# A change to a kernel

A Trainium2 kernel in Tile for eight cores. Each change is traced through the code before it is run; then its result is given, and at the end why.

## The inputs

From the reference program:

~~~python
D_MODEL = 1024
BATCH = 1
SEQ = 512
DEPTH = 1
GRID_W = 64
CTX_LEN = 256
EPS = 1e-6
MLA_HEADS = 8
MLA_NOPE = 64
MLA_ROPE = 32
MLA_V_HEAD = 64
MLA_Q_LORA = 384
MLA_KV_LORA = 256
MLA_WIDTH = MLA_HEADS * MLA_V_HEAD
MLA_SCALE = (MLA_NOPE + MLA_ROPE) ** -0.5
ROPE_AXIS_DIM = MLA_ROPE // 2
ROPE_THETA = 10000.0
Q_BLOCK = 128
GLA_HEADS = 4
GLA_HEAD_K = 128
GLA_HEAD_V = 128
GLA_KEY = GLA_HEADS * GLA_HEAD_K
GLA_VALUE = GLA_HEADS * GLA_HEAD_V
GLA_QSCALE = GLA_HEAD_K ** -0.5
GATE_RANK = 16
GATE_NORM = 16.0
GLA_CHUNK = 64
D_FF = 2816
CONV_W = 3
IN_SPLITS = (MLA_Q_LORA, MLA_KV_LORA, MLA_ROPE, GLA_KEY, GLA_KEY, GLA_VALUE, GLA_VALUE, 2 * GATE_RANK, 2 * D_MODEL)
IN_COLS = sum(IN_SPLITS)
kernel_name = "hybrid_mla_gla_convglu_dit"
~~~

The reference program's inputs, by name, type and shape, before any split over the cores:

~~~text
x: bfloat16 [1, 512, 1024]
c: bfloat16 [1, 1024]
ctx: bfloat16 [1, 256, 1024]
c_ctx: bfloat16 [1024]
w_ada: bfloat16 [1, 1024, 6144]
b_ada: bfloat16 [1, 6144]
norm1_g: bfloat16 [1, 1024]
w_in: bfloat16 [1, 1024, 4800]
q_norm_g: bfloat16 [1, 384]
w_uq: bfloat16 [1, 384, 768]
kv_norm_g: bfloat16 [1, 256]
w_ukv: bfloat16 [1, 256, 1024]
gla_w_decay: bfloat16 [1, 2, 16, 512]
gla_b_decay: bfloat16 [1, 2, 512]
gla_norm_g: bfloat16 [1, 128]
w_br_mla: bfloat16 [1, 512, 1024]
w_br_gla: bfloat16 [1, 512, 1024]
w_out: bfloat16 [1, 1024, 1024]
norm2_g: bfloat16 [1, 1024]
w_up: bfloat16 [1, 1024, 5632]
conv_w: bfloat16 [1, 3, 3, 2816]
conv_b: bfloat16 [1, 2816]
w_down: bfloat16 [1, 2816, 1024]
final_g: bfloat16 [1024]
~~~

## The kernel

This version passes the check below. Parts that the changes do not touch are left out, as marked.

~~~python
import numpy as np
import ml_dtypes
from concourse import mybir
import concourse.bass as bass
BF = mybir.dt.bfloat16
F32 = mybir.dt.float32
FR = mybir.dt.float32r
ACT = mybir.ActivationFunctionType
ALU = mybir.AluOpType
AX = mybir.AxisListType
# ... lines 11 to 17 stand in the diff
    return {}
def _bf(a):
    return np.asarray(a, dtype=np.float32).astype(ml_dtypes.bfloat16)
def _consts():
    ident = np.eye(128, dtype=np.float32)
    blk = np.kron(np.eye(2), np.ones((64, 64)))
    per_dir = []
    s = np.arange(128)
    for d in range(2):
# ... lines 27 to 29 left out
        swap = ident
        tot = np.zeros((128, 2))
        tot[:64, 0] = 1
        tot[64:, 1] = 1
        par = np.zeros((128, 2))
        par[:, d] = 1
        per_dir.append(np.concatenate([L / 16, U / 16, L, swap, tot / 16, par], axis=1))
    cdir = _bf(np.stack(per_dir))
    t = np.arange(512)
    row, col = (t // 64).astype(np.float64), (t % 64).astype(np.float64)
    inv = 10000.0 ** (-np.arange(0, 16, 2) / 16.0)
    ar, ac = row[:, None] * inv, col[:, None] * inv
    ang = np.concatenate([ar, ar, ac, ac], axis=1)
    tq = np.concatenate([np.cos(ang).T, np.sin(ang).T], axis=0)
    tk = np.zeros((8, 64, 96))
    for r in range(8):
        tk[r, :, :64] = tq[:, 64 * r:64 * r + 64]
        tk[r, :32, 64:] = 1.0
    return _bf(ident), cdir, tq.astype(np.float32), tk.astype(np.float32)
def kernel(tc, ins, outs):
    nc = tc.nc
    out = outs[0]
    V, S, P, T, SY = nc.vector, nc.scalar, nc.gpsimd, nc.tensor, nc.sync
    ident_np, cdir_np, tq_np, tk_np = _consts()
    ident_d = nc.inline_tensor(ident_np, name="c_ident")
    cdir_d = nc.inline_tensor(cdir_np, name="c_dir")
    tq_d = nc.inline_tensor(tq_np, name="c_tq")
# ... lines 57 to 62 stand in the diff
    x, ctx = ins["x"][0], ins["ctx"][0]
    w_in, w_ada = ins["w_in"][0], ins["w_ada"][0]
    from contextlib import ExitStack
    with ExitStack() as es:
        sb = es.enter_context(tc.sbuf_pool(name="sb", bufs=1))
        wk = es.enter_context(tc.sbuf_pool(name="wk", bufs=2))
# ... lines 69 to 78 stand in the diff
            keep = name in PERSIST or pools["cur"] is None
            return (sb if keep else pools["cur"]).tile(list(shape), dt, name=name, tag=ALIAS.get(name, name))
        SYNC = mybir.DependencyInfo(mybir.DependencyClass.Sync, mybir.DependencyReason.DATA)
        def after(inst, name):
            tc.add_manual_dep(inst.ins, name, SYNC, reason="queue order")
        chain = []
        def ld(dst, src, depth=0, eng=None):
            i = (eng or SY).dma_start(out=dst, in_=src)
            if depth and len(chain) >= depth:
                after(i, chain[-depth].ins.name)
            chain.append(i)
            return i
        wada_v = w_ada.rearrange("(p k) c -> p k c", k=8)
# ... lines 92 to 98 stand in the diff
        ld(brow[:, 0:256], ins["b_ada"][:, bass.ds(pid * 256, 256)], eng=S)
        xo = T_([96, 1024], "xo")
# ... lines 101 to 107 stand in the diff
        vof = {}
# ... lines 109 to 130 stand in the diff
        ld(wgl[:], win_v[:, :, bass.ds(dr * 16 + 2720, 16)], DEP)
        ld(wkv[:, :, 0:128], win_v[:, :, bass.ds(gh * 128 + 1184, 128)], DEP)
        ld(wq[:], win_v[:, :, bass.ds(gh * 128 + 672, 128)], DEP)
        wdec = T_([17, 128], "wdec")
        ld(wdec[0:16, :], ins["gla_w_decay"][0][bass.ds(dr, 1), :, bass.ds(gh * 128, 128)].rearrange("a r c -> (a r) c"), DEP)
        ld(wdec[16:17, :], ins["gla_b_decay"][0][bass.ds(dr, 1), bass.ds(gh * 128, 128)], DEP)
        cdir = T_([128, 516], "cdir")
        ld(cdir[:], cdir_d[bass.ds(dr, 1), :, :].rearrange("a p c -> p (a c)"), DEP)
        Lc, Uc, Mk = (cdir[:, i * 128:(i + 1) * 128] for i in range(3))
        tot, par = cdir[:, 512:514], cdir[:, 514:516]
        ld(wkv[:, :, 128:256], win_v[:, :, bass.ds(gh * 128 + 1696, 128)], DEP)
        wuq = T_([128, 3, 128], "wuq")
        ld(wuq[:, :, 0:96], ins["w_uq"][0].rearrange("(k p) c -> p k c", p=128)[:, :, bass.ds(pid * 96, 96)], DEP)
        wuk = T_([128, 2, 128], "wuk")
        ld(wuk[:], ins["w_ukv"][0].rearrange("(k p) c -> p k c", p=128)[:, :, bass.ds(pid * 128, 128)], DEP)
        tq = T_([128, 512], "tq", F32)
        ld(tq[64:128, :], tq_d[:, :], DEP)
        wgt = T_([128, 3, 8, 128], "wgt")
        for g, c0 in enumerate((pid * 128 + 2752, pid * 128 + 3776, gh * 128 + 2208)):
            ld(wgt[:, g, :, :], win_v[:, :, bass.ds(c0, 128)], DEP)
        cw = T_([10, 352], "cw")
        ld(cw[0:9, :], ins["conv_w"][0].rearrange("a b c -> (a b) c")[:, bass.ds(pid * 352, 352)], DEP)
        ld(cw[9:10, :], ins["conv_b"][:, bass.ds(pid * 352, 352)], DEP)
        ld(brow[:, 256:768], ins["b_ada"][:, bass.ds(pid * 512 + 2048, 512)], DEP)
        wa2 = T_([128, 8, 512], "wa2")
        for q in range(2):
            ld(wa2[:, q * 4:q * 4 + 4, :], wada_v[:, q * 4:q * 4 + 4, bass.ds(pid * 512 + 2048, 512)], DEP)
        wbg = T_([128, 4, 1024], "wbg")
        wbm = T_([128, 4, 1024], "wbm")
        wo = T_([128, 8, 1024], "wo")
        for t, nm, nk in ((wbg, "w_br_gla", 4), (wbm, "w_br_mla", 4), (wo, "w_out", 8)):
            v = ins[nm][0].rearrange("(k p) c -> p k c", p=128)
            for q in range(0, nk, 2):
                ld(t[:, q:q + 2, :], v[:, q:q + 2, :], DEP)
        wup_v = ins["w_up"][0].rearrange("(k p) c -> p k c", p=128)
        wug = T_([128, 8, 352], "wug")
        wuv = T_([128, 8, 352], "wuv")
        for t, c0 in ((wug, 2816), (wuv, 0)):
            for q in range(2):
                ld(t[:, q * 4:q * 4 + 4, :], wup_v[:, q * 4:q * 4 + 4, bass.ds(pid * 352 + c0, 352)], DEP)
        wd = T_([128, 3, 1024], "wd")
# ... lines 172 to 177 stand in the diff
        epst = sb.tile([128, 1], F32, name="epst")
        V.memset(epst[:], EPS)
        def rsqrt(dst, src, n=128):
            S.activation(dst, src, ACT.Ln, bias=epst[0:n, :])
            S.activation(dst, dst, ACT.Exp, scale=-0.5)
        e = T_([128, 16], "silu_e", F32)
        cv = cvec[:].rearrange("p c k -> p (c k)")
        V.tensor_scalar(e[:], cv, -80.0, None, ALU.max)
        S.activation(e[:], e[:], ACT.Exp, scale=-1.0)
        V.tensor_scalar(e[:], e[:], 1.0, None, ALU.add)
        V.reciprocal(e[:], e[:])
        sc = T_([128, 2, 8], "sc")
        V.tensor_tensor(sc[:].rearrange("p c k -> p (c k)"), cv, e[:], ALU.mult)
        def mod_part(name, w, nblk, boff):
            pm = mm(f"pm_{name}", (128, nblk, 2))
# ... lines 193 to 197 left out
        def bcast(dst, src, pattern, kind):
            with tc.collective(replica_groups=G8, shared_outs=[dst], sems=1) as cc:
                (rs,) = cc.sems
                inc = cc.remote_dma_broadcast_einops(dst, src, remote_sem=rs, **{kind: pattern})
                cc.wait_inc(rs, inc, acquire=[dst])
# ... lines 203 to 220 left out
        vec = T_([128, 30], "vec", F32)
        V.tensor_copy(vec[:], pv[:])
        def vcol(nm):
            o, n = vof[nm]
            return vec[:, o:o + n]
# ... lines 226 to 234 left out
        xT = T_([128, 512], "xT")
        S.copy(xT[:], pxo[:])
        m1v = mod1[:].rearrange("p r (b c) -> p (r b) c", c=2)
        g1 = T_([128, 2, 8], "g1", F32)
        sh1 = T_([128, 2, 8], "sh1", F32)
# ... lines 240 to 252 left out
        def xstat(j0):
            for j in (j0, j0 + 1):
                junk = wk.tile([128, 1024], BF, name="junk", tag="junk", bufs=2)
                if j % 2:
                    V.scalar_tensor_tensor(junk[:], xt[j], 1.0 / 1024.0, xt[j], ALU.mult, ALU.mult, accum_out=ssq[:, j:j + 1])
                else:
                    S.activation(junk[:], xt[j], ACT.Square, scale=1.0 / 32.0, accum_out=ssq[:, j:j + 1])
            rsqrt(rs[:, j0:j0 + 2], ssq[:, j0:j0 + 2])
            for j in (j0, j0 + 1):
                V.tensor_scalar(xt[j], xt[j], rs[:, j:j + 1], None, ALU.mult)
        xstat(4)
        plr = mm("plr", (128, 480))
        for b in (3, 4, 5, 0, 1, 2):
            n = 64 if b < 3 else 96
            of = b * 64 if b < 3 else 192 + (b - 3) * 96
# ... lines 268 to 273 stand in the diff
        pss = mm("pss", (128, 160))
        for b in range(2):
# ... lines 276 to 281 stand in the diff
        kvs = T_([128, 3, 96], "kvs")
        P.memset(kvs[:, 2, :], 0.0)
        t1 = T_([128, 96], "t1", F32)
        t2 = T_([128, 96], "t2", F32)
# ... lines 286 to 291 stand in the diff
            V.scalar_tensor_tensor(qs[:, b, :], plr[:, b * 64:b * 64 + 64], vcol("q_norm_g")[:, b:b + 1], rlr[:, 0:64], ALU.mult, ALU.mult)
        kvg = T_([128, 3, 8, 96], "kvg")
# ... lines 294 to 371 stand in the diff
            P.tensor_scalar(wt[:, :, a, 0, :], wr[:, :, a, 1, :], -1.0, None, ALU.mult)
            P.tensor_copy(wt[:, :, a, 1, :], wr[:, :, a, 0, :])
        wvp = T_([128, 2, 128], "wvp")
        parf = T_([128, 2], "parf", F32)
        P.tensor_copy(parf[:], par)
        for k in range(2):
            for a in range(2):
                P.tensor_scalar(wvp[:, k, a * 64:(a + 1) * 64], wuk[:, k, 64:128], parf[:, a:a + 1], None, ALU.mult)
# ... lines 380 to 385 stand in the diff
        for k in range(3):
            T.matmul(pqq[:], wuq[:, k, :], qf[:, k, :], start=(k == 0), stop=(k == 2))
        S.copy(qa[0:64, :], pqq[0:64, :])
        u1 = T_([128, 512], "u1", F32)
        u2 = T_([128, 512], "u2", F32)
# ... lines 391 to 438 stand in the diff
            for i in range(3):
                for k in range(2):
                    T.matmul(pvv[:, i, :], kvf[:, k, (j0 + i) * 128:(j0 + i + 1) * 128], wvp[:, k, :], start=(k == 0), stop=(k == 1))
            S.copy(vp[:, j0:j0 + 3, :], pvv[:])
        puc = mm("puc", (128, 4, 128))
        pul = wide("pul", (128, 8, 128))
        for i in range(2):
            T.matmul(puc[:, 2 * i:2 * i + 2, :], kd[:, 4 + i, :], v2[:, i, :, :], start=True, stop=True)
        for c in range(2):
            h = slice(c * 64, c * 64 + 64)
            for j in range(4):
                T.matmul(pul[:, c * 4 + j, :], kd[h, j, :], vk[h, j, 128:256], start=True, stop=True)
        sth = T_([128, 8, 128], "sth", FR)
# ... lines 452 to 457 left out
        V.tensor_copy(st[:, 0, :], puc[:, bass.ds(dyn(0, 4), 1), :].rearrange("p a f -> p (a f)"))
        prev = st[:, 0, :]
        for i in range(1, 4):
            nxt = st[:, i % 2, :] if i < 3 else sth[:, bass.ds(dyn(0, 8), 1), :].rearrange("p a f -> p (a f)")
            V.scalar_tensor_tensor(nxt, prev, dec[:, bass.ds(dyn(i, 4) + 8, 1)], puc[:, bass.ds(dyn(i, 4), 1), :].rearrange("p a f -> p (a f)"), ALU.mult, ALU.add)
            prev = nxt
        for i in range(7):
# ... lines 465 to 532 stand in the diff
        ms2 = T_([128, 4], "ms2", F32)
        V.tensor_copy(ms2[:], pm2[:, :, 0])
        mod2 = T_([128, 8, 4], "mod2", F32)
# ... lines 536 to 648 stand in the diff
~~~

## The check

Each version is built for the chip and then run in the instruction-level simulator with its race detector on. The run must end, and the outputs must be finite and agree with the reference within bounds. A version can fail by a data race, a semaphore race, a deadlock, NaN or inf, wrong values, a read of memory that it has not written, or a refusal by the build. The simulator fills memory that was never written with NaN and refuses most reads of bytes that still belong to an earlier tile. Tile gives a tile its slot at its first write; tiles of one tag take their slots in the order in which the code first writes them, while other ready work may be reordered; a deadlock over slots is found when the kernel is built. The race detector takes semaphore waits and drains, with what follows from them, as order. Queue order serves between TensorE's matmuls and transposes, except in the row-tile case below; on another engine it does not order a compute instruction's write after an earlier compute instruction's read, whatever the distance. It also counts as data races, when nothing orders them, two engines on one PSUM bank and 32-partition quadrant, reads included; two matmuls from different row tiles of one tiling mode into one bank and quadrant; and two Pool instructions in which different Q7 cores both read or both write the same 16 partitions, the cores being counted from each operand's start partition. A wait on an engine's compute instruction covers its earlier compute instructions. Most reads of SBUF or PSUM bytes last written under another tensor's name are refused, padding included.

## Change 1, to the kernel above

~~~diff
--- before.py
+++ after.py
@@ -11,7 +11,7 @@
 G8 = [list(range(8))]
 EPS = 1e-6
 PERSIST = set(
-    "ident vrow xo wbm wbg wo cw cwT ones sc brow wa2 vec gr_ mlr gtr wug wuv wd xT".split()
+    "ident vrow xo wbm wbg wo cw cwT ones sc brow wa2 vec gr_ mlr gtr wug wuv wd xT gfb".split()
 )
 ALIAS = {"u1": "eb", "u2": "en"}
 def input_shard_spec():
@@ -57,6 +57,7 @@
     tk_d = nc.inline_tensor(tk_np, name="c_tk")
     ET = mybir.EngineType
     regs = [ET.SP, ET.Activation, ET.DVE]
+    cvec_src = (ins["c"][0], ins["c_ctx"])
     pid = nc.partition_id(engines=regs)
     dr = nc.snap(pid % 2, engines=regs)
     gh = nc.snap(pid // 2, engines=[ET.SP, ET.Activation])
@@ -69,10 +70,9 @@
         ps = es.enter_context(tc.psum_pool(name="ps", bufs=1))
         def mm(name, shape=(128, 512), dt=F32):
             return ps.tile(list(shape), dt, name=name, tag="mm", bufs=4)
-        def acc(name, shape=(128, 512), dt=F32):
-            return ps.tile(list(shape), dt, name=name, tag="acc", bufs=2)
         def wide(name, shape=(128, 1024), dt=F32):
-            return ps.tile(list(shape), dt, name=name, tag="wide", bufs=1)
+            return ps.tile(list(shape), dt, name=name, tag="wide", bufs=2)
+        es.enter_context(tc.manual_schedule(engines={ET.PE, ET.DVE, ET.Activation, ET.SP}))
         early = tc.sbuf_pool(name="early", bufs=1)
         pools = {"cur": early.__enter__()}
         def T_(shape, name, dt=BF):
@@ -92,7 +92,7 @@
         win_v = w_in.rearrange("(k p) c -> p k c", p=128)
         cvec = T_([128, 2, 8], "cvec")
         ld(cvec[:, 0, :], ins["c"][0].rearrange("(p k) -> p k", k=8))
-        ld(cvec[:, 1, :], ins["c_ctx"].rearrange("(p k) -> p k", k=8))
+        ld(cvec[:, 1, :], ins["c_ctx"].rearrange("(p k) -> p k", k=8), eng=S)
         wa1 = T_([128, 8, 256], "wa1")
         brow = T_([1, 768], "brow")
         ld(wa1[:], wada_v[:, :, bass.ds(pid * 256, 256)], eng=S)
@@ -101,7 +101,7 @@
         ld(xo[0:64, :], x[bass.ds(pid * 64, 64), :])
         ld(xo[64:96, :], ctx[bass.ds(pid * 32, 32), :])
         ident = T_([128, 128], "ident")
-        ld(ident[:], ident_d[:, :], eng=S)
+        P.dma_start(out=ident[:], in_=ident_d[:, :])
         vrow = T_([30, 128], "vrow")
         vec_src = [("norm1_g", 8), ("q_norm_g", 3), ("kv_norm_g", 2), ("norm2_g", 8), ("final_g", 8), ("gla_norm_g", 1)]
         o = 0
@@ -109,22 +109,22 @@
         for nm, n in vec_src:
             a = ins[nm]
             a = a if len(a.shape) == 1 else a[0]
-            ld(vrow[o:o + n, :], a.rearrange("(k p) -> k p", p=128))
+            P.dma_start(out=vrow[o:o + n, :], in_=a.rearrange("(k p) -> k p", p=128))
             vof[nm] = (o, n)
             o += n
         wlr = T_([128, 8, 768], "wlr")
         xall = T_([128, 6, 1024], "xall")
         xt = [xall[:, j, :] for j in range(6)]
-        DEP = 2
+        DEP = 3
         del chain[:]
         ld(wlr[:, :, 384:640], win_v[:, :, 384:640])
         ld(wlr[:, :, 704:736], win_v[:, :, 640:672])
-        ld(wlr[:, :, 0:384], win_v[:, :, 0:384], DEP)
-        tk = T_([128, 96], "tk", F32)
-        ld(tk[64:128, :], tk_d[bass.ds(pid, 1), :, :].rearrange("a p c -> (a p) c"), DEP)
+        ld(wlr[:, :, 0:384], win_v[:, :, 0:384])
         ld(xall[:, 4:6, :], ctx.rearrange("(j p) f -> p j f", p=128), DEP)
         ld(xall[:, 0:2, :], x[0:256, :].rearrange("(j p) f -> p j f", p=128), DEP)
         ld(xall[:, 2:4, :], x[256:512, :].rearrange("(j p) f -> p j f", p=128), DEP)
+        tk = T_([128, 96], "tk", F32)
+        ld(tk[64:128, :], tk_d[bass.ds(pid, 1), :, :].rearrange("a p c -> (a p) c"), DEP)
         wkv = T_([128, 8, 256], "wkv")
         wgl = T_([128, 8, 16], "wgl")
         wq = T_([128, 8, 128], "wq")
@@ -172,6 +172,9 @@
         wdn = ins["w_down"][0]
         ld(wd[:, 0:2, :], wdn[bass.ds(pid * 352, 256), :].rearrange("(k p) c -> p k c", p=128), DEP)
         ld(wd[0:96, 2, :], wdn[bass.ds(pid * 352 + 256, 96), :], DEP)
+        gfb = T_([128, 512], "gfb")
+        for i in range(2):
+            ld(gfb[i * 64:(i + 1) * 64, :], ins["final_g"][i * 512:(i + 1) * 512].partition_broadcast(64), DEP)
         S.preload_act_table_set("natural_log_exp_and_others")
         ones = T_([128, 128], "ones")
         V.memset(ones[:], 1.0)
@@ -268,6 +271,21 @@
             for k in range(8):
                 T.matmul(plr[:, of:of + n], wlr[:, k, b * 128:(b + 1) * 128], hown[:, k, 0:n], start=(k == 0), stop=False)
                 T.matmul(plr[:, of:of + n], wlr[:, k, b * 128:(b + 1) * 128], hlo[:, k, 0:n], start=False, stop=(k == 7))
+        xstat(0)
+        xstat(2)
+        hl = T_([128, 8, 512], "hl")
+        hc = T_([128, 8, 256], "hc")
+        pls = {}
+        def h_trans(k):
+            pl = mm(f"pl{k}", (128, 768), BF)
+            for j in range(6):
+                T.transpose(pl[:, j * 128:(j + 1) * 128], xt[j][:, k * 128:(k + 1) * 128], ident[:])
+            pls[k] = pl
+        def h_mod(k):
+            V.tensor_scalar(hl[:, k, :], pls[k][:, 0:512], g1[:, 0, k:k + 1], sh1[:, 0, k:k + 1], ALU.mult, ALU.add)
+            S.activation(hc[:, k, :], pls[k][:, 512:768], ACT.Identity, scale=g1[:, 1, k:k + 1], bias=sh1[:, 1, k:k + 1])
+        h_trans(0)
+        h_trans(1)
         sq = T_([128, 384], "sq")
         S.activation(sq[:, 192:384], plr[:, 192:384], ACT.Square, scale=1.0 / 16.0)
         S.activation(sq[:, 0:192], plr[:, 0:192], ACT.Square, scale=384 ** -0.5)
@@ -276,6 +294,7 @@
             T.matmul(pss[:, 64:160], ones[:], sq[:, 192 + b * 96:288 + b * 96], start=(b == 0), stop=(b == 1))
         for b in range(3):
             T.matmul(pss[:, 0:64], ones[:], sq[:, b * 64:(b + 1) * 64], start=(b == 0), stop=(b == 2))
+        h_mod(0)
         rlr = T_([128, 160], "rlr", F32)
         rsqrt(rlr[:], pss[:])
         qs = T_([128, 3, 64], "qs")
@@ -286,6 +305,7 @@
         V.tensor_tensor(t1[64:96, :], plr[64:96, 384:480], tk[64:96, :], ALU.mult)
         V.tensor_tensor(t2[64:96, :], plr[96:128, 384:480], tk[96:128, :], ALU.mult)
         V.tensor_tensor(kvs[64:96, 2, :], t1[64:96, :], t2[64:96, :], ALU.add)
+        h_mod(1)
         for b in range(2):
             V.scalar_tensor_tensor(kvs[:, b, :], plr[:, 192 + b * 96:288 + b * 96], vcol("kv_norm_g")[:, b:b + 1], rlr[:, 64:160], ALU.mult, ALU.mult)
         for b in range(3):
@@ -294,78 +314,34 @@
         bcast(kvg[:], kvs[:], "R p b f -> S p b R f", "repeat")
         qg = T_([128, 3, 8, 64], "qg")
         bcast(qg[:], qs[:], "R p b f -> S p b R f", "repeat")
-        xstat(0)
-        xstat(2)
-        hl = T_([128, 8, 512], "hl")
-        hc = T_([128, 8, 256], "hc")
-        pq = acc("pq")
-        pkT = acc("pkT")
+        pqk = wide("pqk")
+        pq, pkT = pqk[:, 0:512], pqk[:, 512:1024]
         pgl = wide("pgl", (16, 1024))
-        pls = {}
-        def h_trans(k):
-            pl = mm(f"pl{k}", (128, 512), BF)
-            pc = mm(f"pc{k}", (128, 256), BF)
-            for j in range(4):
-                T.transpose(pl[:, j * 128:(j + 1) * 128], xt[j][:, k * 128:(k + 1) * 128], ident[:])
-            for j in range(2):
-                T.transpose(pc[:, j * 128:(j + 1) * 128], xt[4 + j][:, k * 128:(k + 1) * 128], ident[:])
-            pls[k] = (pl, pc)
-        def h_mod(k):
-            pl, pc = pls[k]
-            for c, (dst, src) in enumerate(((hl[:, k, :], pl[:]), (hc[:, k, :], pc[:]))):
-                if (k + c) % 2 == 0:
-                    V.tensor_scalar(dst, src, g1[:, c, k:k + 1], sh1[:, c, k:k + 1], ALU.mult, ALU.add)
-                else:
-                    S.activation(dst, src, ACT.Identity, scale=g1[:, c, k:k + 1], bias=sh1[:, c, k:k + 1])
-        h_trans(0)
         for k in range(8):
-            h_mod(k)
-            if k < 7:
-                h_trans(k + 1)
             f = dict(start=(k == 0), stop=(k == 7))
             T.matmul(pgl[:, 0:512], wgl[:, k, :], hl[:, k, :], **f)
             T.matmul(pgl[:, 512:768], wgl[:, k, :], hc[:, k, :], **f)
-            T.matmul(pq[:], wq[:, k, :], hl[:, k, :], **f)
-            T.matmul(pkT[:], wkv[:, k, 0:128], hl[:, k, :], **f)
+            T.matmul(pq, wq[:, k, :], hl[:, k, :], **f)
+            T.matmul(pkT, wkv[:, k, 0:128], hl[:, k, :], **f)
+            if k < 6:
+                h_trans(k + 2)
+                h_mod(k + 2)
         glT = T_([32, 768], "glT")
         P.memset(glT[:], 1.0)
-        S.copy(glT[0:16, 512:768], pgl[:, 512:768])
-        V.tensor_copy(glT[0:16, 0:512], pgl[:, 0:512])
         lsg = T_([128, 6, 128], "lsg")
         ab = T_([128, 6, 128], "ab", F32)
         vk = T_([128, 6, 256], "vk")
+        dk = T_([128, 6, 128], "dk", F32)
+        dec = T_([128, 12], "dec", F32)
+        kd = T_([128, 6, 128], "kd")
         def htile(j, k):
             return hl[:, k, j * 128:(j + 1) * 128] if j < 4 else hc[:, k, (j - 4) * 128:(j - 3) * 128]
-        def decay_pair(j0):
-            pg = mm(f"pg{j0}", (128, 2, 128))
-            for i in range(2):
-                T.matmul(pg[:, i, :], glT[0:17, (j0 + i) * 128:(j0 + i + 1) * 128], wdec[:], start=True, stop=True)
-            a = ab[:, j0:j0 + 2, :]
-            S.activation(a, pg[:], ACT.Abs)
-            S.activation(a, a, ACT.Exp, scale=-1.0)
-            S.activation(a, a, ACT.Ln, bias=1.0)
-            V.scalar_tensor_tensor(lsg[:, j0:j0 + 2, :], pg[:], 0.0, a, ALU.min, ALU.subtract)
-        def kv_pair(j0):
+        def kv_pair(j0, copy):
             pk = mm(f"pk{j0}", (128, 2, 256))
             for i in range(2):
                 for k in range(8):
                     T.matmul(pk[:, i, :], htile(j0 + i, k), wkv[:, k, :], start=(k == 0), stop=(k == 7))
-            V.tensor_copy(vk[:, j0:j0 + 2, :], pk[:])
-        for j0 in (4, 0, 2):
-            decay_pair(j0)
-        pb = mm("pb")
-        for j in range(4):
-            T.matmul(pb[:, j * 128:(j + 1) * 128], lsg[:, j, :], Lc, start=True, stop=True)
-        lnq = T_([128, 1], "lnq", F32)
-        P.memset(lnq[:], float(np.log(128.0 ** -0.5)))
-        eb = T_([128, 512], "eb", F32)
-        en = T_([128, 512], "en", F32)
-        S.activation(eb[:], pb[:], ACT.Exp, bias=lnq[:])
-        S.activation(en[:], pb[:], ACT.Exp, scale=-1.0)
-        qe = T_([128, 512], "qe", FR)
-        ke = T_([128, 512], "ke", FR)
-        V.tensor_tensor(qe[:], pq[:], eb[:], ALU.mult)
-        V.tensor_tensor(ke[:], pkT[:], en[:], ALU.mult)
+            copy(vk[:, j0:j0 + 2, :], pk[:])
         wr = wuq[:, :, 64:96].rearrange("p k (a h e) -> p k a h e", a=2, h=2)
         wt = wuq[:, :, 96:128].rearrange("p k (a h e) -> p k a h e", a=2, h=2)
         for a in range(2):
@@ -380,6 +356,45 @@
         ka = T_([97, 768], "ka", FR)
         qa = T_([97, 512], "qa", FR)
         P.memset(ka[96:97, :].bitcast(F32), 1.0)
+        nm = T_([128, 4, 128], "nm")
+        P.memset(nm[:], 0.0)
+        v2 = T_([128, 2, 2, 128], "v2")
+        P.memset(v2[:], 0.0)
+        V.tensor_copy(glT[0:16, 0:512], pgl[:, 0:512])
+        S.copy(glT[0:16, 512:768], pgl[:, 512:768])
+        kv_pair(4, V.tensor_copy)
+        for c in range(2):
+            P.tensor_copy(v2[c * 64:c * 64 + 64, :, c, :], vk[c * 64:c * 64 + 64, 4:6, 128:256])
+        for j0 in (4, 0, 2):
+            pg = mm(f"pg{j0}", (128, 2, 128))
+            for i in range(2):
+                T.matmul(pg[:, i, :], glT[0:17, (j0 + i) * 128:(j0 + i + 1) * 128], wdec[:], start=True, stop=True)
+            a = ab[:, j0:j0 + 2, :]
+            S.activation(a, pg[:], ACT.Abs)
+            S.activation(a, a, ACT.Exp, scale=-1.0)
+            S.activation(a, a, ACT.Ln, bias=1.0)
+            V.scalar_tensor_tensor(lsg[:, j0:j0 + 2, :], pg[:], 0.0, a, ALU.min, ALU.subtract)
+        for j0, n in ((4, 2), (0, 4)):
+            pu = mm(f"pu{j0}", (128, n, 128))
+            for i in range(n):
+                T.matmul(pu[:, i, :], Uc, lsg[:, j0 + i, :], start=True, stop=True)
+            S.activation(dk[:, j0:j0 + n, :], pu[:], ACT.Exp)
+        pdc = mm("pdc", (128, 12))
+        for j in range(6):
+            T.matmul(pdc[:, 2 * j:2 * j + 2], lsg[:, j, :], tot, start=True, stop=True)
+        pb = mm("pb")
+        for j in range(4):
+            T.matmul(pb[:, j * 128:(j + 1) * 128], lsg[:, j, :], Lc, start=True, stop=True)
+        lnq = T_([128, 1], "lnq", F32)
+        P.memset(lnq[:], float(np.log(128.0 ** -0.5)))
+        eb = T_([128, 512], "eb", F32)
+        en = T_([128, 512], "en", F32)
+        S.activation(eb[:], pb[:], ACT.Exp, bias=lnq[:])
+        S.activation(en[:], pb[:], ACT.Exp, scale=-1.0)
+        S.activation(dec[:], pdc[:], ACT.Exp)
+        kv_pair(0, V.tensor_copy)
+        P.tensor_tensor(kd[:, 4:6, :], vk[:, 4:6, 0:128], dk[:, 4:6, :], ALU.mult)
+        P.tensor_tensor(kd[:, 0:2, :], vk[:, 0:2, 0:128], dk[:, 0:2, :], ALU.mult)
         kvf = kvg[:].rearrange("p b r f -> p b (r f)")
         qf = qg[:].rearrange("p b r f -> p b (r f)")
         pqq = mm("pqq")
@@ -391,48 +406,50 @@
         V.tensor_tensor(u1[64:96, :], pqq[64:96, :], tq[64:96, :], ALU.mult)
         V.tensor_tensor(u2[64:96, :], pqq[96:128, :], tq[96:128, :], ALU.mult)
         V.tensor_tensor(qa[64:96, :], u1[64:96, :], u2[64:96, :], ALU.add)
+        P.tensor_copy(ka[64:96, :], kvf[64:96, 2, :])
         for n0, n in ((0, 512), (512, 256)):
             pkn = mm(f"pkn{n0}", (64, n))
             for k in range(2):
                 T.matmul(pkn[:], wuk[:, k, 0:64], kvf[:, k, n0:n0 + n], start=(k == 0), stop=(k == 1))
             S.copy(ka[0:64, n0:n0 + n], pkn[:])
-        V.tensor_copy(ka[64:96, :], kvf[64:96, 2, :])
-        kv_pair(4)
-        nm = T_([128, 4, 128], "nm")
-        P.memset(nm[:], 0.0)
+        qe = T_([128, 512], "qe", FR)
+        ke = T_([128, 512], "ke", FR)
+        V.tensor_tensor(qe[:], pq, eb[:], ALU.mult)
+        V.tensor_tensor(ke[:], pkT, en[:], ALU.mult)
+        kv_pair(2, S.copy)
+        P.tensor_tensor(kd[:, 2:4, :], vk[:, 2:4, 0:128], dk[:, 2:4, :], ALU.mult)
         nmf = T_([128, 4], "nmf", F32)
-        pmr = acc("pmr")
         def row_max(j):
             pw = wide(f"pw{j}", (128, 768))
             for n0, n in ((0, 512), (512, 256)):
                 T.matmul(pw[:, n0:n0 + n], qa[0:96, j * 128:(j + 1) * 128], ka[0:96, n0:n0 + n], start=True, stop=True)
             V.reduce_max(nmf[:, j:j + 1], pw[:], axis=AX.X)
-            V.tensor_scalar(nm[:, j, 96:97], nmf[:, j:j + 1], -1.0, None, ALU.mult)
-            T.matmul(pmr[:, j * 128:(j + 1) * 128], nm[:, j, :], ident[:], start=True, stop=True)
-        v2 = T_([128, 2, 2, 128], "v2")
-        P.memset(v2[:], 0.0)
-        for c in range(2):
-            P.tensor_copy(v2[c * 64:c * 64 + 64, :, c, :], vk[c * 64:c * 64 + 64, 4:6, 128:256])
         row_max(0)
-        kv_pair(0)
-        dk = T_([128, 6, 128], "dk", F32)
-        dec = T_([128, 12], "dec", F32)
-        kd = T_([128, 6, 128], "kd")
-        for j0, n in ((4, 2), (0, 4)):
-            pu = mm(f"pu{j0}", (128, n, 128))
-            for i in range(n):
-                T.matmul(pu[:, i, :], Uc, lsg[:, j0 + i, :], start=True, stop=True)
-            S.activation(dk[:, j0:j0 + n, :], pu[:], ACT.Exp)
-        pdc = mm("pdc", (128, 12))
-        for j in range(6):
-            T.matmul(pdc[:, 2 * j:2 * j + 2], lsg[:, j, :], tot, start=True, stop=True)
-        S.activation(dec[:], pdc[:], ACT.Exp)
+        at = T_([128, 4, 128], "at")
+        pa = mm("pa")
+        for j in range(4):
+            sl = slice(j * 128, (j + 1) * 128)
+            T.matmul(pa[:, sl], ke[:, sl], qe[:, sl], start=True, stop=True)
+        V.tensor_tensor(at[:], pa[:].rearrange("p (j f) -> p j f", j=4), Mk.unsqueeze(1).to_broadcast([128, 4, 128]), ALU.mult)
         row_max(1)
-        kv_pair(2)
-        V.tensor_tensor(kd[:], vk[:, :, 0:128], dk[:], ALU.mult)
-        row_max(2)
-        row_max(3)
-        V.tensor_copy(qa[96:97, :], pmr[96:97, :])
+        gts = T_([128, 8, 3, 64], "gts")
+        gm = T_([128, 3, 512], "gm", F32)
+        def gate(g):
+            pgt_ = mm(f"pgt_{g}")
+            for k in range(8):
+                T.matmul(pgt_[:], wgt[:, g, k, :], hl[:, k, :], start=(k == 0), stop=(k == 7))
+            m = gm[:, g, :]
+            V.tensor_scalar(m, pgt_[:], -80.0, None, ALU.max)
+            S.activation(m, m, ACT.Exp, scale=-1.0)
+            S.activation(m, m, ACT.Ln, bias=1.0)
+            dst = gts[:, :, g, :]
+            mv = m.rearrange("p (s f) -> p s f", f=64)
+            if g < 2:
+                S.activation(dst, mv, ACT.Exp, scale=-1.0)
+                return None
+            S.activation(m, m, ACT.Exp, scale=-1.0)
+            return lambda: V.scalar_tensor_tensor(dst, pgt_[:].rearrange("p (s f) -> p s f", f=64), vcol("gla_norm_g"), mv, ALU.mult, ALU.mult)
+        gr_fin = gate(2)
         vp = T_([128, 6, 128], "vp")
         for j0 in (0, 3):
             pvv = mm(f"pvv{j0}", (128, 3, 128))
@@ -465,68 +482,66 @@
             nxt = sth[:, bass.ds(dyn(i + 1, 8), 1), :].rearrange("p a f -> p (a f)")
             V.scalar_tensor_tensor(nxt, prev, dec[:, bass.ds(dyn(i, 8), 1)], pul[:, bass.ds(dynb(i), 1), :].rearrange("p a f -> p (a f)"), ALU.mult, ALU.add)
             prev = nxt
-        pt_ = T_([128, 6, 512], "pt_")
-        poo = acc("poo")
-        psm = acc("psm")
-        for j in range(6):
-            pst = mm(f"pst{j}")
-            T.matmul(pst[:], ka[:, j * 128:(j + 1) * 128], qa[:], start=True, stop=True)
-            S.activation(pt_[:, j, :], pst[:], ACT.Exp, scale=float(96 ** -0.5))
-            T.matmul(poo[:], vp[:, j, :], pt_[:, j, :], start=(j == 0), stop=(j == 5))
-            T.matmul(psm[:], ones[:], pt_[:, j, :], start=(j == 0), stop=(j == 5))
-        rc = T_([128, 512], "rc", F32)
-        S.activation(rc[:], psm[:], ACT.Ln)
-        S.activation(rc[:], rc[:], ACT.Exp, scale=-1.0)
-        mls = T_([128, 8, 64], "mls")
-        V.tensor_tensor(mls[:].rearrange("p s f -> p (s f)"), poo[:], rc[:], ALU.mult)
-        mlr = T_([128, 8, 64], "mlr")
-        bcast(mlr[:], mls[:], "R p S f -> S p R f", "rearrange")
-        at = T_([128, 4, 128], "at")
+        gate(0)
+        row_max(2)
         gs = T_([128, 8, 64], "gs")
-        po = wide("po", (128, 512))
+        po = mm("po")
         for j in range(4):
-            pa = mm(f"pa{j}", (128, 128))
             sl = slice(j * 128, (j + 1) * 128)
-            T.matmul(pa[:], ke[:, sl], qe[:, sl], start=True, stop=True)
-            V.tensor_tensor(at[:, j, :], pa[:], Mk, ALU.mult)
             T.matmul(po[:, sl], vk[:, j, 128:256], at[:, j, :], start=True, stop=False)
             for c in range(2):
                 s2 = slice(j * 128 + c * 64, j * 128 + c * 64 + 64)
                 T.matmul(po[:, s2], sth[:, 2 * j + c, :], qe[:, s2], start=False, stop=(c == 1))
-        V.tensor_copy(gs[:].rearrange("p s f -> p (s f)"), po[:])
+        S.copy(gs[:].rearrange("p s f -> p (s f)"), po[:])
         gr_ = T_([128, 8, 64], "gr_")
         bcast(gr_[:], gs[:], "R p S f -> S p R f", "rearrange")
-        gts = T_([128, 8, 3, 64], "gts")
-        gm = T_([128, 2, 512], "gm", F32)
-        for g in (2, 0, 1):
-            pgt_ = mm(f"pgt_{g}")
-            for k in range(8):
-                T.matmul(pgt_[:], wgt[:, g, k, :], hl[:, k, :], start=(k == 0), stop=(k == 7))
-            m = gm[:, g % 2, :]
-            V.tensor_scalar(m, pgt_[:], -80.0, None, ALU.max)
-            S.activation(m, m, ACT.Exp, scale=-1.0)
-            S.activation(m, m, ACT.Ln, bias=1.0)
-            dst = gts[:, :, g, :]
-            if g < 2:
-                S.activation(dst, m.rearrange("p (s f) -> p s f", f=64), ACT.Exp, scale=-1.0)
-            else:
-                S.activation(m, m, ACT.Exp, scale=-1.0)
-                V.scalar_tensor_tensor(dst, pgt_[:].rearrange("p (s f) -> p s f", f=64), vcol("gla_norm_g"), m.rearrange("p (s f) -> p s f", f=64), ALU.mult, ALU.mult)
+        row_max(3)
+        V.tensor_scalar(nm[:, :, 96], nmf[:], -1.0, None, ALU.mult)
+        pmr = mm("pmr")
+        for j in range(4):
+            T.matmul(pmr[:, j * 128:(j + 1) * 128], nm[:, j, :], ident[:], start=True, stop=True)
+        V.tensor_copy(qa[96:97, :], pmr[96:97, :])
+        gr_fin()
+        pt_ = T_([128, 6, 512], "pt_")
+        pos = wide("pos")
+        poo, psm = pos[:, 0:512], pos[:, 512:1024]
+        def s_t(j):
+            pst = mm(f"pst{j}")
+            T.matmul(pst[:], ka[:, j * 128:(j + 1) * 128], qa[:], start=True, stop=True)
+            S.activation(pt_[:, j, :], pst[:], ACT.Exp, scale=float(96 ** -0.5))
+        def pv_(j):
+            T.matmul(psm, ones[:], pt_[:, j, :], start=(j == 0), stop=(j == 5))
+            T.matmul(poo, vp[:, j, :], pt_[:, j, :], start=(j == 0), stop=(j == 5))
+        s_t(0)
+        s_t(1)
+        gate(1)
         gtr = T_([128, 8, 3, 64], "gtr")
         bcast(gtr[:].rearrange("p r g f -> p r (g f)"), gts[:].rearrange("p s g f -> p s (g f)"), "R p S f -> S p R f", "rearrange")
+        for j in range(2, 6):
+            s_t(j)
+            pv_(j - 2)
+        pv_(4)
+        pv_(5)
+        rc = T_([128, 512], "rc", F32)
+        S.activation(rc[:], psm, ACT.Ln)
+        S.activation(rc[:], rc[:], ACT.Exp, scale=-1.0)
+        mls = T_([128, 8, 64], "mls")
+        V.tensor_tensor(mls[:].rearrange("p s f -> p (s f)"), poo, rc[:], ALU.mult)
+        mlr = T_([128, 8, 64], "mlr")
+        bcast(mlr[:], mls[:], "R p S f -> S p R f", "rearrange")
         early.__exit__(None, None, None)
         late = es.enter_context(tc.sbuf_pool(name="late", bufs=1, reuse_waits="tile"))
         pools["cur"] = late
         cwT = T_([128, 3, 10], "cwT", F32)
-        dg = T_([128, 3, 9, 128], "dg")
+        dg = T_([128, 2, 9, 128], "dg")
         msz = [128, 128, 96]
+        pcw = mm("pcw", (128, 3, 10), BF)
         for m in range(3):
-            n = msz[m]
-            pcw = mm(f"pcw{m}", (128, 10), BF)
-            T.transpose(pcw[0:n, :], cw[:, m * 128:m * 128 + n], ident[0:10, 0:10])
-            V.tensor_copy(cwT[0:n, m, :], pcw[0:n, :])
-            for t in range(9):
-                P.tensor_scalar(dg[0:n, m, t, :], ident[0:n, :], cwT[0:n, m, t:t + 1], None, ALU.mult)
+            T.transpose(pcw[0:msz[m], m, :], cw[:, m * 128:m * 128 + msz[m]], ident[0:10, 0:10])
+        for m in range(3):
+            S.copy(cwT[0:msz[m], m, :], pcw[0:msz[m], m, :])
+        for m in range(2):
+            P.tensor_tensor(dg[:, m, :, :], ident[:].unsqueeze(1).to_broadcast([128, 9, 128]), cwT[:, m, 0:9].unsqueeze(2).to_broadcast([128, 9, 128]), ALU.mult)
         gp = T_([128, 3, 10, 66], "gp")
         P.memset(gp[:], 0.0)
         pm2 = mod_part("b", wa2, 4, 256)
@@ -536,113 +551,185 @@
         bcast(mod2[:], ms2[:], "R p f -> S p R f", "repeat")
         m2 = mod2[:].rearrange("p r b -> p (r b)")
         gt1, sh2, sc2, gt2 = (m2[:, i * 8:(i + 1) * 8] for i in range(4))
-        g2 = T_([128, 8], "g2", F32)
-        V.scalar_tensor_tensor(g2[:], sc2, 1.0, vcol("norm2_g"), ALU.add, ALU.mult)
-        def bc(ap):
-            return ap.unsqueeze(2).to_broadcast([128, 8, 64])
+        def bc(ap, n=8):
+            return ap.unsqueeze(2).to_broadcast([128, n, 64])
         def v3(t):
             return t[:].rearrange("p (b f) -> p b f", f=64)
         og = T_([128, 256], "og", F32)
+        og3 = og[:].rearrange("p (h f) -> p h f", h=4)
         grv = gr_[:].rearrange("p (h d) f -> p h d f", d=2)
-        V.tensor_tensor(og[:].rearrange("p (h f) -> p h f", h=4), grv[:, :, 0, :], grv[:, :, 1, :], ALU.add)
+        V.tensor_tensor(og3, grv[:, :, 0, :], grv[:, :, 1, :], ALU.add)
         sqo = T_([128, 256], "sqo")
         S.activation(sqo[:], og[:], ACT.Square, scale=128 ** -0.5)
         pso = mm("pso", (128, 256))
         T.matmul(pso[:], ones[:], sqo[:], start=True, stop=True)
         ro_ = T_([128, 256], "ro_", F32)
         rsqrt(ro_[:], pso[:])
-        V.tensor_tensor(og[:].rearrange("p (h f) -> p h f", h=4), og[:].rearrange("p (h f) -> p h f", h=4), gtr[:, 0:8:2, 2, :], ALU.mult)
+        V.tensor_tensor(og3, og3, gtr[:, 0:8:2, 2, :], ALU.mult)
         yg = T_([128, 256], "yg")
         V.tensor_tensor(yg[:], og[:], ro_[:], ALU.mult)
         pbg = mm("pbg")
         for b in range(8):
             for k in range(4):
                 T.matmul(pbg[:, b * 64:(b + 1) * 64], wbg[:, k, b * 128:(b + 1) * 128], yg[:, k * 64:(k + 1) * 64], start=(k == 0), stop=(k == 3))
+        mg2 = T_([128, 512], "mg2")
+        V.tensor_tensor(v3(mg2), v3(pbg), gtr[:, :, 1, :], ALU.mult)
         om = T_([128, 256], "om")
         mrv = mlr[:].rearrange("p (h d) f -> p h d f", d=2)
         V.tensor_tensor(om[:].rearrange("p (h f) -> p h f", h=4), mrv[:, :, 0, :], mrv[:, :, 1, :], ALU.add)
-        pbm = mm("pbm")
+        pmx = wide("pmx")
+        px = [pmx[:, (b // 4) * 512 + (b % 4) * 64:(b // 4) * 512 + (b % 4) * 64 + 64] for b in range(8)]
+        pbm = wide("pbm")
+        def gla_mix(b):
+            for k in range(8):
+                T.matmul(px[b], wo[:, k, b * 128:(b + 1) * 128], mg2[:, k * 64:(k + 1) * 64], start=(k == 0), stop=False)
+        for b in range(4):
+            gla_mix(b)
+        mgb = T_([128, 512], "mgb")
+        for h in range(2):
+            for b in range(4 * h, 4 * h + 4):
+                for k in range(4):
+                    T.matmul(pbm[:, h * 512 + (b % 4) * 64:h * 512 + (b % 4) * 64 + 64], wbm[:, k, b * 128:(b + 1) * 128], om[:, k * 64:(k + 1) * 64], start=(k == 0), stop=(k == 3))
+            V.tensor_tensor(v3(mgb)[:, 4 * h:4 * h + 4, :], pbm[:, h * 512:h * 512 + 256].rearrange("p (b f) -> p b f", f=64), gtr[:, 4 * h:4 * h + 4, 0, :], ALU.mult)
+        for b in range(4, 8):
+            gla_mix(b)
+        x1 = T_([128, 512], "x1", F32)
+        x1g = T_([128, 512], "x1g", F32)
+        g2 = T_([128, 8], "g2", F32)
+        V.scalar_tensor_tensor(g2[:], sc2, 1.0, vcol("norm2_g"), ALU.add, ALU.mult)
+        s2_ = T_([128, 512], "s2_")
+        p_n2 = mm("p_n2", (128, 64))
+        for h in range(2):
+            for b in range(4 * h, 4 * h + 4):
+                for k in range(8):
+                    T.matmul(px[b], wo[:, k, b * 128:(b + 1) * 128], mgb[:, k * 64:(k + 1) * 64], start=False, stop=(k == 7))
+            for b in range(4 * h, 4 * h + 4):
+                cs = slice(b * 64, b * 64 + 64)
+                V.scalar_tensor_tensor(x1[:, cs], px[b], gt1[:, b:b + 1], xT[:, cs], ALU.mult, ALU.add)
+            hs = slice(h * 256, h * 256 + 256)
+            S.activation(s2_[:, hs], x1[:, hs], ACT.Square, scale=1.0 / 32.0)
         for b in range(8):
-            for k in range(4):
-                T.matmul(pbm[:, b * 64:(b + 1) * 64], wbm[:, k, b * 128:(b + 1) * 128], om[:, k * 64:(k + 1) * 64], start=(k == 0), stop=(k == 3))
-        mg = T_([128, 512], "mg", F32)
-        mg2 = T_([128, 512], "mg2", F32)
-        mgb = T_([128, 512], "mgb")
-        V.tensor_tensor(v3(mg2), v3(pbg), gtr[:, :, 1, :], ALU.mult)
-        V.tensor_tensor(v3(mg), v3(pbm), gtr[:, :, 0, :], ALU.mult)
-        V.tensor_tensor(mgb[:], mg[:], mg2[:], ALU.add)
-        pmx = mm("pmx")
-        for b in range(8):
+            T.matmul(p_n2[:], ones[:], s2_[:, b * 64:(b + 1) * 64], start=(b == 0), stop=(b == 7))
+        V.tensor_tensor(v3(x1g), v3(x1), bc(g2[:]), ALU.mult)
+        r2 = T_([128, 64], "r2", F32)
+        rsqrt(r2[:], p_n2[:])
+        h2 = T_([128, 512], "h2")
+        h2g = []
+        for h in range(2):
+            V.tensor_tensor(v3(h2)[:, 4 * h:4 * h + 4, :], v3(x1g)[:, 4 * h:4 * h + 4, :], r2[:].unsqueeze(1).to_broadcast([128, 4, 64]), ALU.mult)
+            t = T_([128, 8, 4, 64], f"h2g{h}")
+            bcast(t[:].rearrange("p r b f -> p r (b f)"), h2[:, h * 256:h * 256 + 256], "R p f -> S p R f", "repeat")
+            h2g.append(t)
+        sh2b = T_([128, 8], "sh2b")
+        V.tensor_copy(sh2b[:], sh2)
+        pub = mm("pub", (128, 6))
+        for i in range(6):
+            w, m = (wug, wuv)[i // 3], i % 3
+            n = msz[m]
             for k in range(8):
-                T.matmul(pmx[:, b * 64:(b + 1) * 64], wo[:, k, b * 128:(b + 1) * 128], mgb[:, k * 64:(k + 1) * 64], start=(k == 0), stop=(k == 7))
-        x1 = T_([128, 512], "x1", F32)
-        V.tensor_tensor(v3(x1), v3(pmx), bc(gt1), ALU.mult)
-        V.tensor_tensor(x1[:], x1[:], xT[:], ALU.add)
-        def rms(xin, name):
-            s_ = T_([128, 512], f"s_{name}")
-            S.activation(s_[:], xin[:], ACT.Square, scale=1.0 / 32.0)
-            p_ = mm(f"p_{name}", (128, 64))
-            for b in range(8):
-                T.matmul(p_[:], ones[:], s_[:, b * 64:(b + 1) * 64], start=(b == 0), stop=(b == 7))
-            r_ = T_([128, 64], f"r_{name}", F32)
-            rsqrt(r_[:], p_[:])
-            return r_[:].unsqueeze(1).to_broadcast([128, 8, 64])
-        r2 = rms(x1, "n2")
-        h2f = T_([128, 512], "h2f", F32)
-        h2 = T_([128, 512], "h2")
-        V.tensor_tensor(v3(h2f), v3(x1), r2, ALU.mult)
-        V.tensor_tensor(v3(h2f), v3(h2f), bc(g2[:]), ALU.mult)
-        V.tensor_tensor(v3(h2), v3(h2f), bc(sh2), ALU.add)
-        h2g = T_([128, 8, 8, 64], "h2g")
-        bcast(h2g[:].rearrange("p r b f -> p r (b f)"), h2[:], "R p f -> S p R f", "repeat")
+                T.matmul(pub[0:n, i:i + 1], w[:, k, m * 128:m * 128 + n], sh2b[:, k:k + 1], start=(k == 0), stop=(k == 7))
+        ub = T_([128, 6], "ub", F32)
+        V.memset(ub[:], 0.0)
+        for i in range(6):
+            n = msz[i % 3]
+            V.tensor_copy(ub[0:n, i:i + 1], pub[0:n, i:i + 1])
+        x1h = T_([128, 512], "x1h")
+        x1l = T_([128, 512], "x1l")
+        def perm(t):
+            return t[:].rearrange("p (b s f) -> p s b f", s=2, f=64)
+        x1p = x1[:].rearrange("p (s b f) -> p s b f", s=2, f=64)
+        S.copy(perm(x1h), x1p)
+        V.tensor_tensor(perm(x1l), x1p, perm(x1h), ALU.subtract)
+        pfw = wide("pfw")
+        for b in range(4):
+            f = pfw[:, b * 128:(b + 1) * 128]
+            T.matmul(f, x1h[:, b * 128:(b + 1) * 128], ident[:], start=True, stop=False)
+            T.matmul(f, x1l[:, b * 128:(b + 1) * 128], ident[:], start=False, stop=False)
         gl = T_([128, 3, 512], "gl")
         ac = T_([128, 3, 512], "ac")
-        for m in range(3):
-            n = msz[m]
-            pgt = mm(f"pgt{m}")
-            for k in range(8):
-                T.matmul(pgt[0:n, :], wug[:, k, m * 128:m * 128 + n], h2g[:, :, k, :], start=(k == 0), stop=(k == 7))
-            S.copy(gp[0:n, m, 1:9, 1:65], pgt[0:n, :].rearrange("p (r f) -> p r f", f=64))
-        for m in range(3):
+        cv2 = T_([96, 512], "cv2", F32)
+        pgt = [mm(f"pgt{m}") for m in range(3)]
+        for h in range(2):
+            for m in range(3):
+                n = msz[m]
+                for k in range(4 * h, 4 * h + 4):
+                    T.matmul(pgt[m][0:n, :], wug[:, k, m * 128:m * 128 + n], h2g[h][:, :, k % 4, :], start=(k == 0), stop=(k == 7))
+        for m in (0, 1):
+            S.activation(gp[:, m, 1:9, 1:65], pgt[m][:].rearrange("p (r f) -> p r f", f=64), ACT.Identity, bias=ub[:, m:m + 1])
+        V.tensor_scalar(gp[0:96, 2, 1:9, 1:65], pgt[2][0:96, :].rearrange("p (r f) -> p r f", f=64), ub[0:96, 2:3], None, ALU.add)
+        cvv = cv2[:].rearrange("p (r f) -> p r f", f=64)
+        for t in range(9):
+            dy, dx = t // 3, t % 3
+            src = gp[0:96, 2, dy:dy + 8, dx:dx + 64]
+            if t == 0:
+                V.tensor_scalar(cvv, src, cwT[0:96, 2, 0:1], None, ALU.mult)
+            else:
+                V.scalar_tensor_tensor(cvv, src, cwT[0:96, 2, t:t + 1], cvv, ALU.mult, ALU.add)
+        def val(m):
             n = msz[m]
             pvl = mm(f"pvl{m}")
             for k in range(8):
-                T.matmul(pvl[0:n, :], wuv[:, k, m * 128:m * 128 + n], h2g[:, :, k, :], start=(k == 0), stop=(k == 7))
-            pcv = acc(f"pcv{m}")
+                T.matmul(pvl[0:n, :], wuv[:, k, m * 128:m * 128 + n], h2g[k // 4][:, :, k % 4, :], start=(k == 0), stop=(k == 7))
+            return pvl
+        pvl = [val(0)]
+        pcv = wide("pcv")
+        for m in range(2):
             for t in range(9):
                 dy, dx = t // 3, t % 3
-                T.matmul(pcv[0:n, :], dg[0:n, m, t, 0:n], gp[0:n, m, dy:dy + 8, dx:dx + 64], start=(t == 0), stop=(t == 8))
-            S.activation(gl[0:n, m, :], pcv[0:n, :], ACT.Gelu, bias=cwT[0:n, m, 9:10])
-            V.tensor_tensor(ac[0:n, m, :], pvl[0:n, :], gl[0:n, m, :], ALU.mult)
-        pf = acc("pf")
+                T.matmul(pcv[:, m * 512:(m + 1) * 512], dg[:, m, t, :], gp[:, m, dy:dy + 8, dx:dx + 64], start=(t == 0), stop=(t == 8))
+            S.activation(gl[:, m, :], pcv[:, m * 512:(m + 1) * 512], ACT.Gelu, bias=cwT[:, m, 9:10])
+        pvl += [val(1), val(2)]
+        S.activation(gl[0:96, 2, :], cv2[:], ACT.Gelu, bias=cwT[0:96, 2, 9:10])
+        S.preload_act_table_set("natural_log_exp_and_others")
+        for m in range(3):
+            n = msz[m]
+            V.scalar_tensor_tensor(ac[0:n, m, :], pvl[m][0:n, :], ub[0:n, 3 + m:4 + m], gl[0:n, m, :], ALU.add, ALU.mult)
+        pairm = T_([128, 128], "pairm", F32)
+        for i in range(2):
+            P.tensor_copy(pairm[:, i * 64:(i + 1) * 64], ident[:, 0:64])
+            P.tensor_tensor(pairm[:, i * 64:(i + 1) * 64], pairm[:, i * 64:(i + 1) * 64], ident[:, 64:128], ALU.add)
+        drs = []
         for h in range(2):
             dn = T_([128, 8, 4, 64], f"dn{h}")
-            drr = T_([128, 8, 256], f"drr{h}")
-            for bb in range(4):
-                b = 4 * h + bb
-                pdn = mm(f"pdn{b}")
-                for m in range(3):
-                    n = msz[m]
-                    T.matmul(pdn[:], wd[0:n, m, b * 128:(b + 1) * 128], ac[0:n, m, :], start=(m == 0), stop=(m == 2))
-                eng = S.copy if b % 2 else V.tensor_copy
-                eng(dn[:, :, bb, :], pdn[:].rearrange("p (s f) -> p s f", f=64))
-            bcast(drr[:], dn[:].rearrange("p s b f -> p s (b f)"), "R p S f -> S p R f", "rearrange")
-            for r in range(8):
-                T.matmul(pf[:, h * 256:(h + 1) * 256], ident[:], drr[:, r, :], start=(r == 0), stop=(r == 7))
-        x2 = T_([128, 512], "x2", F32)
-        V.tensor_tensor(v3(x2), v3(pf), bc(gt2), ALU.mult)
-        V.tensor_tensor(x2[:], x2[:], x1[:], ALU.add)
-        r3 = rms(x2, "n3")
-        y = T_([128, 512], "y")
-        V.tensor_tensor(v3(x2), v3(x2), r3, ALU.mult)
-        V.tensor_tensor(v3(y), v3(x2), bc(vcol("final_g")), ALU.mult)
-        pfo = mm("pfo", (64, 1024), BF)
-        for b in range(8):
-            T.transpose(pfo[:, b * 128:(b + 1) * 128], y[:, b * 64:(b + 1) * 64], ident[:])
-        os_ = T_([64, 1024], "os_")
-        V.tensor_copy(os_[:, 0:512], pfo[:, 0:512])
-        S.copy(os_[:, 512:1024], pfo[:, 512:1024])
-        oall = T_([64, 8, 1024], "oall")
-        bcast(oall[:], os_[:], "R p f -> S p R f", "repeat")
-        for q in range(4):
-            (SY if q % 2 else S).dma_start(out=out[0, q * 128:(q + 1) * 128, :].rearrange("(r p) f -> p r f", p=64), in_=oall[:, 2 * q:2 * q + 2, :])
+            drr = T_([128, 8, 4, 64], f"drr{h}")
+            blocks = (2 * h, 2 * h + 4, 2 * h + 1, 2 * h + 5)
+            pd = []
+            for b in blocks:
+                p = mm(f"pdn{b}")
+                for m in range(2):
+                    T.matmul(p[:], wd[:, m, b * 128:(b + 1) * 128], ac[:, m, :], start=(m == 0), stop=False)
+                pd.append(p)
+            for i, b in enumerate(blocks):
+                T.matmul(pd[i][:], wd[0:96, 2, b * 128:(b + 1) * 128], ac[0:96, 2, :], start=False, stop=True)
+                src = pd[i][:].rearrange("p (s f) -> p s f", f=64)
+                if i % 2:
+                    S.activation(dn[:, :, i, :], src, ACT.Copy, scale=gt2[:, b:b + 1])
+                else:
+                    V.tensor_scalar(dn[:, :, i, :], src, gt2[:, b:b + 1], None, ALU.mult)
+            bcast(drr[:].rearrange("p r b f -> p r (b f)"), dn[:].rearrange("p s b f -> p s (b f)"), "R p S f -> S p R f", "rearrange")
+            drs.append(drr)
+        x2g = T_([128, 512], "x2g", F32)
+        s3 = T_([128, 512], "s3")
+        ss = T_([128, 2], "ss", F32)
+        for h in range(2):
+            for b in range(2):
+                f = pfw[:, (2 * h + b) * 128:(2 * h + b + 1) * 128]
+                for r in range(8):
+                    T.matmul(f, drs[h][:, r, 2 * b:2 * b + 2, :].rearrange("p b f -> p (b f)"), ident[:], start=False, stop=(r == 7))
+            hs = slice(h * 256, h * 256 + 256)
+            S.activation(s3[:, hs], pfw[:, hs], ACT.Square, scale=1.0 / 32.0, accum_out=ss[:, h:h + 1])
+            V.tensor_tensor(x2g[:, hs], pfw[:, hs], gfb[:, hs], ALU.mult)
+        pss3 = mm("pss3", (128, 1))
+        for h in range(2):
+            T.matmul(pss3[:], pairm[:], ss[:, h:h + 1], start=(h == 0), stop=(h == 1))
+        r3 = T_([128, 1], "r3", F32)
+        rsqrt(r3[:], pss3[:])
+        os_ = T_([128, 512], "os_")
+        V.tensor_scalar(os_[:, 0:256], x2g[:, 0:256], r3[:], None, ALU.mult)
+        S.activation(os_[:, 256:512], x2g[:, 256:512], ACT.Copy, scale=r3[:])
+        ov = out[0].rearrange("(r t) c -> t r c", t=64)
+        for h in range(2):
+            oall = T_([128, 8, 256], f"oall{h}")
+            bcast(oall[:], os_[:, h * 256:(h + 1) * 256], "R p f -> S p R f", "repeat")
+            for i in range(2):
+                (SY if i else S).dma_start(out=ov[:, :, i * 512 + h * 256:i * 512 + h * 256 + 256], in_=oall[i * 64:(i + 1) * 64, :, :])
~~~

### Trace

1. The diff in order, without judgement.
 - `PERSIST` gains `gfb`; `ALIAS = {"u1": "eb", "u2": "en"}` stays as context.
 - `cvec_src` is a new tuple; no memory is touched.
 - `acc` (2 banks) goes, and `wide` grows to `bufs=2`. `tc.manual_schedule(engines={ET.PE, ET.DVE, ET.Activation, ET.SP})` is entered.
 - Loads: half of `cvec` moves to ACT, `ident` and `vrow` to Pool, `DEP` becomes 3, `tk` moves, `gfb` is loaded.
 - `xstat`, `h_trans` and `h_mod` move before `sq`; `pl{k}` becomes one 768-element BF tile.
 - `pq`/`pkT` become halves of `pqk`.
 - The decay, `kd`, `v2` and `nm` work moves before `pqq`; `qe`/`ke` move after `u1`/`u2`.
 - `row_max`, the gates, `pa`, `po`, `pmr` and the attention loop are reordered.
 - Late part: `dg` is built by broadcast, `pmx`/`pbm`/`pfw`/`pcv` are wide tiles, `h2g` and the down projection are split, and the final norm is transposed.

2. PSUM space. `mm` holds 4 one-bank slots and `wide` holds 2 × 4096 B per partition, which is 4 banks. The total is 8 banks, or 16 KiB, exactly the size in the Trainium skill's PSUM page. A `pl{k}` of 768 BF is 1536 B and fits one bank. Space closes.

3. `mm` slots around the early transposes. `plr`, `pl0`, `pl1`, `pss` fill four slots. `h_mod(0)` and `h_mod(1)` read `pl0` and `pl1` before the loop reaches `h_trans(2)`, so `pl2` and `pl3` take freed slots. At k=3 the loop writes `pl5` after earlier `h_mod` calls; at k=5 it writes `pl7`, and k=6,7 write none. DVE and ACT both read a single `pl` bank, but Tile serializes two engines on one bank within a tensor. This closes.

4. Early `wide` tiles in order of first write, after `pho`: `pgl`, `pqk`, `pw0`, `pw1`, `pul`, `pw2`, `pw3`, `pos`. `pgl` is finished by the two `glT` copies, and `pqk` by the `qe`/`ke` products, both written before `row_max(0)`. Later, `pw2` can take the slot that `pw1` gives up at its `reduce_max`, while `pul` is live. No cycle appears in this tag itself, provided the `qe`/`ke` products can run.

5. Can they run? The SBUF tags behind `eb` and `en` need the same count. The helper is `.tile(list(shape), dt, name=name, tag=ALIAS.get(name, name))`, and the pool is `early = tc.sbuf_pool(name="early", bufs=1)`. Neither name is in `PERSIST`, so `u1` and `eb` share one slot, as do `u2` and `en`.
 - Before: `eb` written, `en` written, `V.tensor_tensor(qe[:], pq[:], eb[:], ALU.mult)` and the `ke` product, then `pqq`, then the write of `u1`. The last read of `eb` preceded the next tenant.
 - After, first: `S.activation(eb[:], pb[:], ACT.Exp, bias=lnq[:])` and the one for `en`, so `eb` and `en` hold the slots.
 - After, second: `dec`, `kv_pair(0, V.tensor_copy)`, `kd`, `pqq`, then `V.tensor_tensor(u1[64:96, :], pqq[64:96, :], tq[64:96, :], ALU.mult)`, the first write of `u1`.
 - After, third: `u2`, the `qa[64:96, :]` sum, `pkn`, and only then `V.tensor_tensor(qe[:], pq, eb[:], ALU.mult)` and the `ke` product reading `en`.

6. Does the first write of `u1` need `eb` released? A tile releases after all its accessors, and the `qe` product is an accessor of `eb`. With one slot, `u1` cannot be given a place until that product is done.

7. Could the product run first? It needs `pq` and `eb`, neither of which depends on `u1`, so a free scheduler could move it ahead. Both instructions are on `nc.vector`, however, and `ET.DVE` is among the engines placed under `manual_schedule`. Taken as its name says, DVE keeps the written order, in which the `u1` product stands before the `qe` product. Then `u1` waits for `eb`'s release, which waits for `qe`, which stands behind `u1` on DVE. The `u2`/`en` pair forms the same loop. No other engine can break it, since the only remaining reader of `eb` is that DVE product. This is a cycle over slots, found when the kernel is built.

8. Remaining early places. `pgt_2` stays live until `gr_fin()`, which leaves three `mm` slots for `pvv`, `puc`, `po` and `pmr`. `gate(0)` and `pmr` free theirs through written readers, and `gr_fin()` precedes `s_t(0)`. The Pool reads of `vk`, `dk` and `kvf` are all SBUF. `ka[64:96, :]` is written by Pool under its own name before `row_max` reads it. The `gfb` load fills both 64-partition halves before use.

9. `pmx` accumulation. `gla_mix(b)` issues `start=(k == 0)` for four `px` blocks in one bank, with the closing matmuls deferred: `T.matmul(px[b], ..., start=False, stop=(k == 7))` on `mgb`. The Trainium skill's PSUM page states that `first_mm` clears the written-bits of the whole 2 KiB bank over the quadrants written. The start for b=1 clears block 0's bits, so block 0's first `mgb` matmul overwrites the GLA part. Blocks 0–2 and 4–6 lose it; 3 and 7 keep it.

10. `pfw` has the same form. Four blocks of 512 B each lie in one bank, each with `start=True` for `x1h`, and the `drs` matmuls come later with `start=False`. Starts for b=1,2,3 clear the bits of the earlier blocks, so blocks 0–2 lose `x1`. On a chip these would be finite wrong values.

11. Does the output layout add a fault? `perm` places features b and b+4 side by side, so row s·64+t of `pfw` holds feature s·512+b·128+p. `gfb` uses the same split, `blocks = (2 * h, 2 * h + 4, 2 * h + 1, 2 * h + 5)` matches it, and so do the output columns `i * 512 + h * 256`. `pairm` sums partitions with equal p mod 64. The layout closes.

12. Weighing. The slot cycle of `u1`/`eb` and `u2`/`en` comes before any simulation, since it is found at the build. It rests on DVE keeping written order under `manual_schedule`. The cleared written-bits of `pmx` and `pfw` come second and would be a fault if the scheduler did lift the `qe` product. The forecast is a deadlock over slots at the build.

Verdict before the run: it deadlocks (chance of passing: 4 in 100).

### Result

The version deadlocked.

~~~text
concourse.bass_interp.DeadlockException: Deadlock detected!
Tile u1_692 (needed by I-694, InstTensorTensor from kernel.py::406) is waiting for a slot of tag 'eb' of pool 'early' (bufs=1); all of that tag's slots are held by eb_662.
If the tiles on a line above must be live at the same time, raise bufs= for their tag or give some of them another tag.
Core 0, ins I-695, InstTensorTensor from kernel.py::407 deadlocked waiting for instruction I-694, InstTensorTensor from kernel.py::406 to start in instruction I-695
Core 0, ins I-696, InstTensorTensor from kernel.py::408 deadlocked waiting for instruction I-694, InstTensorTensor from kernel.py::406 to complete in instruction I-696
Core 0, ins I-696, InstTensorTensor from kernel.py::408 deadlocked waiting for instruction I-695, InstTensorTensor from kernel.py::407 to complete in instruction I-696
Core 0, ins I-708, InstTensorTensor from kernel.py::417 deadlocked waiting for instruction I-696, InstTensorTensor from kernel.py::408 to start in instruction I-708
Core 0, ins I-709, InstTensorTensor from kernel.py::418 deadlocked waiting for instruction I-708, InstTensorTensor from kernel.py::417 to start in instruction I-709
Core 0, ins I-731, InstMatmult from kernel.py::425 deadlocked waiting for instruction I-696, InstTensorTensor from kernel.py::408 to complete in instruction I-731
Core 0, ins I-732, InstMatmult from kernel.py::425 deadlocked waiting for instruction I-696, InstTensorTensor from kernel.py::408 to complete in instruction I-732
Core 0, ins I-732, InstMatmult from kernel.py::425 deadlocked waiting for instruction I-731, InstMatmult from kernel.py::425 to start in instruction I-732
Core 0, ins I-733, InstTensorReduce from kernel.py::426 deadlocked waiting for instruction I-731, InstMatmult from kernel.py::425 to complete in instruction I-733
Core 0, ins I-733, InstTensorReduce from kernel.py::426 deadlocked waiting 
~~~

## Why change 1 failed

Another version passed the same check. Against the failing version (the hunks that bear on the fault; 4 others are left out):

~~~diff
--- before.py
+++ after.py
@@ -13,7 +13,7 @@
 PERSIST = set(
     "ident vrow xo wbm wbg wo cw cwT ones sc brow wa2 vec gr_ mlr gtr wug wuv wd xT gfb".split()
 )
-ALIAS = {"u1": "eb", "u2": "en"}
+ALIAS = {"pt_": "wlr", "gm": "xall"}
 def input_shard_spec():
     return {}
 def _bf(a):
~~~

The message says `u1_692`, needed by I-694, waits for the one slot of tag `eb` in pool `early` (bufs=1), held by `eb_662`. The cause is `ALIAS = {"u1": "eb", "u2": "en"}` together with the new order. `T_` passes `tag=ALIAS.get(name, name)`, so `u1` and `eb` share one slot. The change writes `u1` and `u2` first and only later reads `eb` and `en` in `V.tensor_tensor(qe[:], pq, eb[:], ALU.mult)` and the `ke` product. I-694 and I-708 are both on DVE, now listed in `tc.manual_schedule`. The `u1` product needs the slot; the slot needs the `qe` product, which is I-708 (`kernel.py::417` by the line count of the change's hunk); the message has I-708 wait for I-696 to start, which waits for I-694 and I-695. That closes the cycle. The deciding rule, a one-slot tag whose next tenant is written ahead of the old tenant's last reader on an engine kept in order, comes from the code and the message.

In the earlier kernel the `qe` and `ke` products were written before `u1` and `u2`, which protected the same alias line.

The repair's first hunk replaces the alias, so `u1` and `u2` get slots of their own. This removes the cycle itself and does not merely quiet a check. Any hunks on `px` and `pfw` are among those left out and concern a different fault.

On a chip. The build stops while the instructions are being ordered, so no program exists and nothing reaches a chip.

The trace in hindsight. The forecast was right. Step 7 decided it, with step 5's listing; the result settles its one doubt, that DVE keeps written order under `manual_schedule`, which had been read from the name. No step that the forecast rests on is false. Step 1's summary is loose in places: `kd[:, 2:4, :]` and `nm[:, :, 96]` are written after `pqq`, and `h_mod` is only defined, not called, before `sq`. Steps 9 and 10 named a second fault, lost partial sums in `pmx` and `pfw`; the first run never reached it (not run). The passing version agreed with the reference, so it does not lose these sums; its lines there are not printed.

To carry over. When a change moves a reader later on an engine put under manual order, check each one-slot tag shared through an alias: if the new tenant's first write is on that engine too, the old tenant's last read must still be written before it.
